# A change to a kernel

A Trainium2 kernel in Tile. Each change is traced through the code before it is run; then its result is given, and at the end why.

## The inputs

From the reference program:

~~~python
D_MODEL = 1024
BATCH = 1
SEQ = 2048
DEPTH = 1
D_INNER = D_MODEL
HEAD_DIM = 64
N_HEADS = D_INNER // HEAD_DIM
N_MIXERS = 2
GRID_W = 64
NA_ROWS = 8
NA_COLS = 16
NA_QBLOCK = 16
NA_KBLOCK = NA_QBLOCK + NA_COLS
DIL_PAIRS = ((128, 1), (512, 4), (2048, 16))
N_DIL_GROUPS = len(DIL_PAIRS)
RMS_EPS = 1e-6
NEG_INF = -1e30
kernel_name = "hybrid_natten_dilated_encoder"
_drawn_inputs = setup_inputs
def setup_inputs(seed: int = 0) -> dict:
    key = jax.random.key(seed)
    ks = jax.random.split(key, 10)
    f32 = jnp.float32
    n_in_a = 4 * D_INNER
    n_in_b = (3 * N_DIL_GROUPS + 1) * D_INNER
    return {
        "x": jax.random.normal(ks[0], (BATCH, SEQ, D_MODEL), f32),
        "norm_0": 1.0 + 0.02 * jax.random.normal(ks[1], (D_MODEL,), f32),
        "w_in_0": jax.random.normal(ks[2], (D_MODEL, n_in_a), f32) * D_MODEL ** -0.5,
        "rpb_0": 0.02 * jax.random.normal(ks[3], (N_HEADS, 2 * NA_ROWS - 1, 2 * NA_COLS - 1), f32),
        "w_out_0": jax.random.normal(ks[4], (D_INNER, D_MODEL), f32) * D_INNER ** -0.5,
        "norm_1": 1.0 + 0.02 * jax.random.normal(ks[5], (D_MODEL,), f32),
        "w_in_1": jax.random.normal(ks[6], (D_MODEL, n_in_b), f32) * D_MODEL ** -0.5,
        "w_out_1": jax.random.normal(ks[7], (D_INNER, D_MODEL), f32) * D_INNER ** -0.5,
        "norm_f": 1.0 + 0.02 * jax.random.normal(ks[8], (D_MODEL,), f32),
    }
def setup_inputs(seed=0):
    import zlib
    import numpy as np
    out = dict(_drawn_inputs(seed))
    spreads = {}
    factors = {'norm_0': 8.0, 'rpb_0': 24.106, 'norm_f': 8.985}
    for name, (base, spread) in spreads.items():
        noise = np.random.default_rng([zlib.crc32(name.encode()), seed]).standard_normal(out[name].shape)
        drawn = base * np.exp(spread * noise) if base else spread * noise
        out[name] = __import__('jax').numpy.asarray(drawn.astype(out[name].dtype))
    for name, factor in factors.items():
        out[name] = (out[name] * factor).astype(out[name].dtype)
    return out
~~~

## The kernel

This version passes the check below. Parts that the changes do not touch are left out, as marked.

~~~python
from contextlib import ExitStack
import numpy as np
import concourse.bass as bass
import concourse.tile as tile
from concourse import mybir
from concourse._compat import with_exitstack
from concourse.masks import make_identity
F32 = mybir.dt.float32
F32R = mybir.dt.float32r
BF16 = mybir.dt.bfloat16
I32 = mybir.dt.int32
AF = mybir.ActivationFunctionType
OP = mybir.AluOpType
PSUM = bass.MemoryType.PSUM
DRAM = bass.MemoryType.DRAM
S, D, H, HD = 2048, 1024, 16, 64
ROWS, GW, KH, KW = 32, 64, 8, 16
NK = D // 128
NU = 4 * D // 256
NP = H // 2
# ... lines 21 to 34 left out
MASK_ALL = sum(sum(n) for n in MASK_N[:2])
LAST_ALL = sum(MASK_N[2])
KINDS = {"q": 0, "k": 4, "v": 8, "g": 12}
def mask_table():
    out = []
    for t, (u0, u1) in enumerate(TYPE_ROWS):
        T = (0, 1, 3)[t]
        for c, (v0, v1) in enumerate(TYPE_COLS):
            C = (0, 1, 3)[c]
            half, qr, col, strip, kr, kc = np.ogrid[:2, T * 8:T * 8 + 8, :8, :(v1 - v0) // 8, T * 8 + u0:T * 8 + u1, :8]
            qc = C * 16 + half * 8 + col
            kc = C * 16 + v0 + strip * 8 + kc
            rs = np.clip(qr - KH // 2, 0, ROWS - KH)
            cs = np.clip(qc - KW // 2, 0, GW - KW)
            ok = (kr >= rs) & (kr < rs + KH) & (kc >= cs) & (kc < cs + KW)
            out.append(np.where(ok, 0.0, NEG).astype(np.float32).reshape(128, -1))
    return np.concatenate(out, axis=1)
def strips(C):
    out = []
    for s in range(KEY_COLS[C][0] // 8, KEY_COLS[C][1] // 8):
        halves = [h for h in range(2) if abs(2 * C + h - s) <= 1]
        out.append((s, s - KEY_COLS[C][0] // 8, halves[0] * 64, len(halves) * 64))
    return out
@with_exitstack
def build(ctx, tc, x, xr, xt, wg, rpb, last, w_out, n0, nf, masks, out):
    nc = tc.nc
# ... lines 61 to 68 stand in the diff
    def pool(name, bufs):
        p = ctx.enter_context(tc.tile_pool(name=name, bufs=bufs))
        return lambda shape, dt, nm: p.tile(shape, dt, name=nm, tag=name)
    one = ctx.enter_context(tc.tile_pool(name="one", bufs=1))
    xs = pool("xs", 32)
    wp = pool("wp", 8)
    raw = pool("raw", 6)
    kp = pool("kp", 4)
    qp = pool("qp", 2)
# ... lines 78 to 93 left out
    lp = pool("lp", 1)
    ev = pool("ev", 8)
    rbp = pool("rbp", 3)
    tiny = ctx.enter_context(tc.tile_pool(name="tiny", bufs=6))
    banks = ctx.enter_context(tc.tile_pool(name="banks", bufs=8, space=PSUM))
    def bank(n, name):
        return banks.tile([128, n], F32, name=name, tag="bank")
    z = ev([128, 512], BF16, "z")
    nc.vector.memset(z, 0.0)
    zp = bank(512, "zp")
    for _ in range(8):
        nc.tensor.matmul(zp, z[:, :128], z, start=True, stop=True)
    ident = one.tile([128, 128], F32, name="ident")
    make_identity(nc, ident)
    ones = one.tile([128, 128], F32, name="ones")
# ... lines 109 to 114 stand in the diff
    def rsqrt(y, m, n):
        h = tiny.tile([128, 8], I32, name="h")[:, :n]
        a = tiny.tile([128, 8], F32, name="a")[:, :n]
        nc.vector.tensor_scalar(h, m.bitcast(I32), 1, None, op0=OP.arith_shift_right)
        nc.vector.tensor_scalar(y.bitcast(I32), h, -1, 0x5F3759DF, op0=OP.mult, op1=OP.add)
        for _ in range(3):
            nc.vector.tensor_tensor(a, y, y, OP.mult)
            nc.vector.scalar_tensor_tensor(a, a, -0.5, m, op0=OP.mult, op1=OP.mult)
            nc.vector.scalar_tensor_tensor(y, a, 1.5, y, op0=OP.add, op1=OP.mult)
    MK = []
    def load_masks():
        MK.append(mkp([128, MASK_ALL], BF16, "mk"))
# ... lines 127 to 131 left out
    def load_item(it):
        kind, a, b = it
        t = raws[it] = raw([128, 512], F32, "raw")
        asked_at[it] = clock[0]
        if kind == "x":
            nc.sync.dma_start(t, xt[a * 128:(a + 1) * 128, b * 512:(b + 1) * 512])
        elif kind == "w":
# ... lines 139 to 141 left out
    def use_item(it):
        kind, a, b = it
        state["event"] = clock[0]
        t = raws.pop(it)
        if kind == "x":
            normed("x%d1" % (a // 4 + 1), b, a % 4, t)
            split_to(hh[a, b], hl[a, b], t, None)
        elif kind == "w":
            u, ph = a
            if KINDS["v"] <= u < KINDS["g"]:
# ... lines 152 to 156 left out
                s = slice(u % 2 * 256, u % 2 * 256 + 256)
# ... lines 158 to 161 left out
            nc.scalar.activation(h, t, AF.Copy)
            nc.vector.tensor_tensor(l, t, h.bitcast(F32), OP.subtract)
        else:
            h, l = xs([128, 512], F32R, "woh"), xs([128, 512], F32R, "wol")
            woh[a, b], wol[a, b] = h, l
            nc.scalar.activation(h, t, AF.Copy)
            nc.vector.tensor_tensor(l, t, h.bitcast(F32), OP.subtract)
# ... lines 169 to 172 left out
            rows[c] = tiny.tile([128, 8], F32, name="ss")
        i = 2 * (t % 4) + half
        nc.scalar.activation(tile_, tile_, AF.Square, accum_out=rows[c][:, i:i + 1])
    def stats(c):
        ss = rows.pop(c)
        m = tiny.tile([128, 8], F32, name="m")[:, :4]
# ... lines 179 to 184 stand in the diff
        for i in range(4):
            nc.vector.tensor_scalar(dg[:, i * 128:(i + 1) * 128], ident, rt[:, 4 * c + i:4 * c + i + 1], None,
                                    op0=OP.mult)
        dgs[c] = h, l = ev([128, 512], F32R, "dgh"), ev([128, 512], F32R, "dgl")
        nc.scalar.activation(h, dg, AF.Copy)
        nc.vector.tensor_tensor(l, dg, h.bitcast(F32), OP.subtract)
    def spread_rstd(c):
# ... lines 192 to 196 left out
        if c < 2:
            nc.scalar.activation(lay("k", rb[c]), of("k", p), AF.Copy)
        else:
            nc.scalar.activation(rb[c], p, AF.Copy)
    def reorder_rstd(c):
        t = rbp([128, 512], F32, "rb")
        nc.scalar.activation(t.rearrange("p (s r c) -> p s r c", r=8, c=8),
                             rb[c].rearrange("p (r s c) -> p s r c", s=8, c=8), AF.Copy)
# ... lines 205 to 211 left out
    for n, (k, j, ph, c) in enumerate(halves):
# ... lines 213 to 217 left out
    for n, (k, j, ph, c) in enumerate(halves):
# ... lines 219 to 225 left out
    clock = [0.0]
    freed = set()
    state = dict(used=0, loaded=0, half=-1, done_halves=0, event=0.0)
    def may_use(it):
        kind, a, b = it
# ... lines 231 to 245 left out
    quiet = [False]
    def consume(n, asked=False, turn=False):
        for _ in range(n):
            load_ahead()
            if attending[0] and not asked and not turn:
                return
            if state["used"] == len(items) or not may_use(items[state["used"]]):
                return
            if attending[0] and clock[0] - asked_at[items[state["used"]]] < 32 and not asked:
                return
            it = items[state["used"]]
            state["used"] += 1
            use_item(it)
    def need(it):
        while it in items[state["used"]:]:
            before = state["used"]
            consume(1, True)
            assert state["used"] > before, (it, items[state["used"]])
    def of(kind, t):
        return t.rearrange("p (r c s) -> p r s c", c=8, s=8) if kind == "k" else t.rearrange("p (n s) -> p s n", s=8)
    def lay(kind, t):
        return t.rearrange("p (r s c) -> p r s c", s=8, c=8) if kind == "k" else t.rearrange("p (s n) -> p s n", s=8)
    later = []
    def store(key, lag, f):
        n = len(later)
        while n and later[n - 1][0] > clock[0] + lag:
            n -= 1
        later.insert(n, (clock[0] + lag, key, f))
    def due(n):
        clock[0] += n
        while later and later[0][0] <= clock[0]:
            later.pop(0)[2]()
    written = set()
    def must(*keys):
        assert all(k in written for k in keys), keys
        for n in range(len(later) - 1, -1, -1):
            if later[n][1] in keys:
# ... lines 283 to 285 left out
    def evac(kind, hp, c, p, then):
        tmp = ev([128, 512], F32, "tmp")
        nc.vector.tensor_tensor(lay(kind, tmp), of(kind, p), lay(kind, rb[c]), OP.mult)
        then.append(lambda: give(kind, hp, c, tmp))
    def give(kind, hp, c, t, bank_=False):
        while sum(e[1][0] in "kqg" for e in later) > 1:
            later.pop(0)[2]()
        s = slice(c * 512, c * 512 + 512)
        written.add((kind, hp, c))
        to, at = (lambda o: lay(kind, o), of(kind, t)) if bank_ else (lambda o: o, t)
        if kind == "g":
            sg = ev([128, 512], F32, "sg")
            nc.scalar.activation(to(sg), at, AF.Tanh, scale=0.5)
# ... lines 299 to 316 stand in the diff
            if k in (1, 4, 7):
                consume(1)
            b = 2 * a + k // 4
            cols = slice(k % 4 * 128, k % 4 * 128 + 128)
            need(("w", w, b))
            need(("x", k, c))
            nc.tensor.matmul(p, wh[w, b][:, cols], hh[k, c], start=(k == 0), stop=False)
            yield 1
            nc.tensor.matmul(p, wh[w, b][:, cols], hl[k, c], start=False, stop=False)
            yield 1
            nc.tensor.matmul(p, wl[w, b][:, cols], hh[k, c], start=False, stop=(k == NK - 1))
            if k % 4 == 3 and n == last_use["w", w]:
                freed.add((*w, b))
            yield 1
# ... lines 331 to 337 stand in the diff
    order7 = (1, 6, 2, 7, 5, 4, 3)
    uses = {1: ("A11", "B11"), 2: ("A12", "B21"), 3: ("S4", "B22"), 4: ("A22", "T4"),
            5: ("S1", "T1"), 6: ("S2", "T2"), 7: ("S3", "T3")}
    quarter = {"A11": 0, "A12": 1, "A21": 2, "A22": 3}
    def seven_products(us, c0, X1, also):
        seq = [(n, P) for n in range(len(us)) for P in order7]
        last = len(us) - 1
        A, F, B, U = {}, {}, {}, {}
        made = [0]
        def load_w(n, f):
            A[n, f] = raw([128, 512], F32, "raw")
# ... lines 349 to 351 left out
        def form(n, P):
            src = A[n, uses[P][0]]
            F[n, P] = t = wp([128, 2, 512], F32R, "f")
            nc.scalar.activation(t[:, 0], src, AF.Copy)
            nc.vector.tensor_tensor(t[:, 1], src, t[:, 0].bitcast(F32), OP.subtract)
        def sum_(n, f):
            a, b, o = {"S1": ("A21", "A22", OP.add), "S2": ("S1", "A11", OP.subtract),
                       "S3": ("A11", "A21", OP.subtract), "S4": ("A12", "S2", OP.subtract)}[f]
            A[n, f] = xp([128, 512], F32, "s") if f in ("S1", "S2") else A[n, {"S3": "A21", "S4": "A12"}[f]]
            nc.vector.tensor_tensor(A[n, f], A[n, a], A[n, b], o)
        def product(n, P):
# ... lines 363 to 367 left out
            for k in range(4):
                c = slice(k * 128, k * 128 + 128)
# ... lines 370 to 374 left out
        def keep(n):
            kind = us[n][0]
            U[n, 1] = ep([128, 512], F32, "p1")
            nc.scalar.activation(lay(kind, U[n, 1]), of(kind, B[n, 1]), AF.Copy)
        def add(n, i, P):
            kind = us[n][0]
            U[n, i] = xp([128, 512], F32, "u")
            nc.vector.tensor_tensor(lay(kind, U[n, i]), of(kind, B[n, P]), lay(kind, U[n, 1]), OP.add)
        def out_(n, a, c, P, u, then):
            kind, j = us[n]
# ... lines 385 to 402 left out
        def run():
            then = []
            for i, (n, P) in enumerate(seq):
                product(n, P)
                kind, j = us[n]
                now, then = then, []
                if P == 1:
                    keep(n)
                elif P == 6:
                    add(n, "2", 6)
                elif P == 2:
                    if c0 == 0:
                        evac(kind, 2 * j, c0, B[n, 2], then)
                    else:
                        then.append(lambda kind=kind, j=j, p=B[n, 2]: give(kind, 2 * j, c0, p, True))
                elif P == 7:
                    add(n, "3", 7)
                elif P == 5:
                    out_(n, 1, c0 + 1, 5, U[n, "3"], then)
                elif P == 4:
                    out_(n, 1, c0, 4, U[n, 1], then)
                elif P == 3:
                    out_(n, 0, c0 + 1, 3, U[n, "2"], then)
                for f in now:
# ... lines 427 to 435 left out
    def load_x(c0, f, k, to, cols=slice(0, 512)):
        r, c = int(f[1]) - 1, int(f[2]) - 1 + c0
        nc.sync.dma_start(to[:, cols], xt[(4 * r + k) * 128:(4 * r + k + 1) * 128, c * 512 + cols.start:c * 512 + cols.stop])
    def normed(f, c, k, t):
        nc.vector.scalar_tensor_tensor(t, t, gain(f, k), rb[c], op0=OP.mult, op1=OP.mult)
    def split_to(h, l, t, scale):
        if scale is None:
            nc.scalar.activation(h, t, AF.Copy)
            nc.vector.tensor_tensor(l, t, h.bitcast(F32), OP.subtract)
        else:
            nc.scalar.activation(h, t, AF.Copy, scale=scale)
            nc.vector.scalar_tensor_tensor(l, t, scale, h.bitcast(F32), op0=OP.mult, op1=OP.subtract)
    VR, W = {}, {}
    def load_v0(u, a, b, t=None, cols=slice(0, 512), by=nc.sync):
        key = u, a, b
        if key not in VR:
# ... lines 452 to 464 stand in the diff
                del VR[u, a, b]
    ps = {}
    def values_of(X1, u, ts, ks):
        for t in ts:
            if ks[0] == 0:
                ps[t] = bank(512, "pv")
        for k in ks:
            x = X1["B%d%d" % (k // 4 + 1, ts[0] // 4 % 2 + 1)][k % 4]
            h, l = W[u, k // 2][0][:, k % 2], W[u, k // 2][1][:, k % 2]
            for m, (a, b) in enumerate(((x[0], h), (x[0], l), (x[1], h))):
                for t in ts:
                    o = slice(t % 4 * 128, t % 4 * 128 + 128)
# ... lines 477 to 483 left out
    def stage_one():
# ... lines 485 to 488 left out
        land = {f: [p([128, n], F32, "land")[:, :512] for _ in range(4)]
                for f, p, n in (("x12", kp, 960), ("x22", xp, 512), ("x11", vh, 512))}
        sixth = sixths()
        land["x21"] = [spot[:, k] for k in range(3)] + [lp([128, 512], F32, "land")]
        slots = [(mp, 512)] * 6 + [(qp, 512)] * 2 + [(sp, 512)] * 2 + sixth[:2] + [(vh, 512)] * 4
        slots += sixth[2:] + [(kp, 960)] * 4
        def load(f, k):
            load_x(0, f, k, land[f][k])
        def split(f, t, k, scale=None):
            if f == "T1":
                X1.setdefault(f, []).append((xs([128, 512], F32R, "h"), xs([128, 512], F32R, "l")))
            elif f[0] == "T":
                X1.setdefault(f, []).append((place_of(slots.pop(0)), place_of(slots.pop(0))))
            split_to(*X1[f][k], t, scale and gain(scale, k))
# ... lines 503 to 510 left out
        def also(n, i):
# ... lines 512 to 542 left out
            if n == 0:
                if i == 0:
                    for a, b in ((0, 0), (1, 0), (0, 1)):
                        load_v0(0, a, b)
                    X2["B11"] = [(xs([128, 512], F32R, "h"), xs([128, 512], F32R, "l")) for _ in range(4)]
                    for k in (0, 1):
                        split_to(*X2["B11"][k], L2["x11"][k], None)
                elif i == 1:
                    for a, b in ((1, 1), (0, 2), (1, 2)):
                        load_v0(0, a, b)
                    for k in (2, 3):
                        split_to(*X2["B11"][k], L2["x11"][k], None)
                    split_v(0, 0, 0)
                    split_v(0, 1, 0)
                elif i == 2:
                    X2["B21"] = [(xs([128, 512], F32R, "h"), xs([128, 512], F32R, "l")) for _ in range(4)]
                    split_v(0, 0, 1)
                elif i == 3:
                    split_v(0, 1, 1)
# ... lines 562 to 564 left out
                    for a in range(2):
                        load_v0(0, a, 3)
                elif i in (4, 5):
                    for k in (0, 1) if i == 4 else (2, 3):
                        split_to(*X2["B21"][k], L2["x21"][k], None)
                    if i == 5:
                        split_v(0, 0, 2)
                        split_v(0, 1, 2)
# ... lines 573 to 575 left out
        parts_ = slice(0, 256), slice(256, 512)
        load_v0(0, 0, 0, cols=parts_[0], by=nc.scalar)
        load_x(0, "x11", 0, land["x11"][0], parts_[0])
        nc.scalar.activation(onesr, ones, AF.Copy)
        load_v0(0, 1, 0, cols=parts_[0])
        load_x(0, "x11", 0, land["x11"][0], parts_[1])
        load_v0(0, 0, 0, cols=parts_[1])
# ... lines 583 to 592 stand in the diff
        load_rows(*halves_of(0)[:6])
        for k in range(4):
            load("x22", k)
        for k in range(NK):
            if k == 0:
                for h in range(2):
# ... lines 599 to 605 stand in the diff
                split_v(0, 0, 0, (1,))
                split_v(0, 1, 0, (1,))
            elif k % 2 == 0:
                split_v(0, 0, k // 2)
                split_v(0, 1, k // 2)
            f = "x%d1" % (k // 4 + 1)
            split("B" + f[1:], land[f][k % 4], k % 4, f)
            values_of(X1, 0, (0, 1, 2, 3), (k,))
        for k in range(4):
            split("B12", land["x12"][k], k, "x12")
        square_rows(*halves_of(0)[:6])
        load_rows(*halves_of(0)[6:])
        for a, b in ((0, 0), (1, 0), (0, 1), (1, 1)):
            load_v0(1, a, b)
        values_of(X1, 0, (4, 5), range(4))
        for k in range(4):
            split("B22", land["x22"][k], k, "x22")
# ... lines 623 to 630 left out
        for a, b in ((0, 2), (1, 2), (0, 3), (1, 3)):
            load_v0(1, a, b, ev([128, 512], F32, "raw") if b == 3 else None)
        for b in range(4):
            values_of(X1, 0, (6, 7), (2 * b, 2 * b + 1))
            if b == 0:
                split_v(1, 0, 0)
                split_v(1, 1, 0)
# ... lines 638 to 641 left out
            else:
                split_v(1, 0, b)
                split_v(1, 1, b)
        for k in range(4):
            y = ev([128, 512], F32, "y")
            a, b, c = land["x11"][k], land["x12"][k], land["x22"][k]
            nc.scalar.activation(y, b, AF.Copy, scale=gain("x12", k))
            nc.vector.tensor_tensor(b, b, a, OP.subtract)
# ... lines 650 to 665 left out
        def t1(*ks):
            return lambda: [split("T1", land["x12"][k], k, "x11") for k in ks]
# ... lines 668 to 687 left out
    def stage_two():
# ... lines 689 to 693 left out
        slots = {"T2": [(mp, 512)] * 4 + [(kp, 960)] * 4,
                 "T3": [(sp, 512)] * 2 + sixth[:5] + [(lp, 512)],
                 "T4": [(vh, 512)] * 4 + [(mp, 512)] * 2 + [sixth[5], (qp, 512)]}
        def also(n, i):
            if n == 0:
# ... lines 699 to 701 left out
                elif i == 1:
                    load_e(0, xp)[1]()
                    load_masks()
                if i in (1, 2, 3, 4):
                    consume(1)
                if i == 5:
                    consume(2)
# ... lines 709 to 718 stand in the diff
                values_of(X2, u, ts, (2 * b, 2 * b + 1))
                if b < len(do):
                    do[b]()
        def both(*fs):
            return lambda: [f() for f in fs]
        def block(f, x, *ks):
            def g():
                if f not in X2:
                    X2[f] = [(xs([128, 512], F32R, "h"), xs([128, 512], F32R, "l")) for _ in range(4)]
                for k in ks:
                    normed(f, 3, k, x[k])
                    split_to(*X2[f][k], x[k], None)
            return g
        def w(u, b):
            return lambda: [split_v(u, a, b) for a in range(2)]
        def lw(u, *bs):
            return lambda: [load_v0(u, a, b) for b in bs for a in range(2)]
        def v(u, *ts):
            return lambda: [evac_v(u, t, ps[t]) for t in ts]
        def t123(*ks):
            def g():
                for k in ks:
                    a, b, c = x11[k], x12[k], x22[k]
                    nc.vector.tensor_tensor(c, c, b, OP.subtract)
                    nc.vector.tensor_tensor(b, b, a, OP.subtract)
                    nc.vector.tensor_tensor(a, a, c, OP.add)
            return g
        def t4(*ks):
            def g():
                for k in ks:
                    nc.vector.tensor_tensor(x21[k], x21[k], x11[k], OP.subtract)
            return g
        def form(f, x, *ks):
            def g():
                for k in ks:
                    h, l = (place_of(a) for a in slots[f][2 * k:2 * k + 2])
                    X2.setdefault(f, []).append((h, l))
                    split_to(h, l, x[k], None)
            return g
        def t1(*ks):
            def g():
                for k in ks:
                    split_to(*X2["B12"][k], x12[k], None)
# ... lines 762 to 770 left out
        pair(1, (14,), both(v(1, 13), form("T3", x22, 0)), form("T3", x22, 1))
        pair(1, (15,), both(v(1, 14), lambda: ahead(-9, -1)), form("T3", x22, 2), form("T3", x22, 3))
        pair(1, (8,), both(v(1, 15), lambda: ahead(-8, -1)), t1(0), t1(1), lambda: ahead(-7, -1))
        pair(1, (9,), both(v(1, 8), t1(2)), t1(3), lambda: ahead(-6, -1), form("T4", x21, 0))
        pair(1, (10,), both(v(1, 9), form("T4", x21, 1)), form("T4", x21, 2), form("T4", x21, 3))
        pair(1, (11,), both(v(1, 10), lambda: ahead(-5)), lambda: ahead(-4), both(lambda: ahead(-3), lambda: ahead(-2)),
             both(lambda: ahead(-1), v(1, 11)))
# ... lines 778 to 783 left out
    def projections():
        for n, (kind, j, ph, c) in enumerate(halves):
            state["half"] = n
            w = (KINDS[kind] + j, ph)
            for a in range(2):
# ... lines 789 to 792 left out
                if n == len(halves) - 1:
# ... lines 794 to 796 left out
                    else:
                        store(("og0",), 9, lambda: split_og(0))
                consume(1)
                p = yield from group(w, a, c, n)
                state["event"] = clock[0]
                give(kind, 2 * j + a, c, p, True)
            state["done_halves"] = n + 1
    KT, VT, QT, EM, SG, E = {}, {}, {}, {}, {}, {}
    LAST, stored_at = {}, {}
    order = [(p, 0) for p in range(NP)] + [(p, T) for p in range(NP) for T in (1, 2)] + [(p, 3) for p in range(NP)]
    pairs = [(p, T, (h, h + 1)) for p, T in order for h in (0, 2)]
    N = len(pairs)
    lastp = {T: p for p, T in order}
    def slot(T, p):
        return 7 if p == lastp[T] else p - (p > lastp[T])
    def width(C):
        return KEY_COLS[C][1] - KEY_COLS[C][0]
    def load_k(p, T):
# ... lines 815 to 836 stand in the diff
        rows = vd[p // 4][p % 4].rearrange("(k s) d -> k s d", s=8)[8 * r0:8 * r1]
        VT[p, T] = t = vp([128, 1024], F32, "vt").rearrange("p (s d) -> p s d", s=8)
        nc.sync.dma_start(t[:8 * (r1 - r0)], rows)
    def load_sg(p, T):
        must(("g", p, T))
        SG[p, T] = sp([128, 512], F32, "sgt")
# ... lines 843 to 849 left out
    def bias(p, ty, cty):
        m0 = sum(sum(n) for n in MASK_N[:ty]) + sum(MASK_N[ty][:cty])
# ... lines 852 to 859 left out
    def load_last(p):
        if p % 2:
            ts = [mp([128, 512], F32, "em") for _ in range(6)]
        else:
            m = mkp([128, 1536], F32, "em")
            e = [ep([128, 512], F32, "em") for _ in range(2)]
            ts = [m[:, :288], m[:, 288:576], m[:, 576:960], m[:, 960:1344], e[0], e[1]]
        fs = []
        at = 0
        for cty, n in enumerate(MASK_N[2]):
            for s in range(2):
                EM[p, 2, cty, s] = t = ts.pop(0)[:, :n]
                fs.append(lambda t=t, a=at, n=n, s=s: nc.sync.dma_start(t, last[2 * p + s, :, a:a + n]))
            at += n
        return fs
# ... lines 875 to 892 stand in the diff
            n = (r1 - r0) * width(C)
            X[i, C] = [xp([128, 512], F32, f"x{s}")[:, :n] for s in range(2)]
            for s in range(2):
                o = 2 * j + s
                nc.vector.tensor_tensor_reduce(X[i, C][s], pst[s], EM[p, ROW_TYPE[T], COL_TYPE[C], s], -1.0, 1e38,
                                               OP.add, OP.min, st[:, o:o + 1])
            if between and j == 0:
                between()
            for s in range(2):
# ... lines 902 to 914 stand in the diff
        p, T = order[m]
        put, at = {}, [1024, 1024]
        for C in range(4):
            full, part = split(C)
            for b, blk in enumerate(full):
                for s in range(2):
                    for h in range(2):
                        put[C, blk[0], s, h] = C * 256 + b * 128 + s * 64
            for blk in part:
                for s in range(2):
                    h = blk[2] // 64
                    put[C, blk[0], s, h] = at[h]
                    at[h] += 64
        return put
    def turns(m):
        p, T = order[m]
# ... lines 931 to 934 left out
        def copy(b):
            w = (512, 512, 384)[b]
            for h in range(2):
                (nc.vector.tensor_copy if h else lambda o, i_: nc.scalar.activation(o, i_, AF.Copy))(
                    t[:k, h, b * 512:b * 512 + w], banks_[b, h][:k, :w])
        for b in range(2):
# ... lines 941 to 945 left out
            for C in (2 * b, 2 * b + 1):
                full, part = split(C)
                for blks in (full, part):
                    for blk in blks:
                        for s in range(2):
                            for h in range(2):
                                if (C, blk[0], s, h) in put:
                                    lists[h].append((put[C, blk[0], s, h], C, s, blk[1] * k))
            for h in range(2):
                lists[h].sort()
            for n in range(max(len(l) for l in lists)):
                for h in range(2):
                    if n < len(lists[h]):
                        o, C, s, at = lists[h][n]
# ... lines 960 to 964 left out
    def values(i):
        p, T, cs = pairs[i]
        k = 8 * (KEY_ROWS[T][1] - KEY_ROWS[T][0])
        put = places(i // 2)
        if cs[0] == 0:
            O[p, T] = bank(512, "o")
        o = O[p, T]
        vt = VT[p, T]
        t = PT[i // 2]
        for C in cs:
            X.pop((i, C))
            full, part = split(C)
            for b, (strip, _, q0, nq) in enumerate(full + part):
                for s in range(2):
                    h = slice(q0 // 64, (q0 + nq) // 64)
                    at = put[C, strip, s, h.start]
                    to = o[s * 64:s * 64 + 64, C * 128 + q0:C * 128 + q0 + nq]
                    nc.tensor.matmul(to.rearrange("d (h q) -> d h q", q=64) if nq > 64 else to,
                                     vt[:k, strip, s * 64:s * 64 + 64], t[:k, h, at:at + 64] if nq > 64 else t[:k, h.start, at:at + 64],
                                     start=b == 0, stop=b == len(full + part) - 1, skip_group_check=True)
        if cs[1] == 3:
            del VT[p, T]
            og = ev([128, 512], F32, "og")
            nc.vector.tensor_tensor(og, o, SG.pop((p, T)), OP.mult)
            def keep():
                nc.sync.dma_start(ogd[T][:, :, slot(T, p)], og.rearrange("p (i q) -> p i q", i=4))
                written.add(("og", p, T))
                stored_at[p, T] = clock[0]
            def direct():
                t = lp([128, 512], F32R, "last")
                LAST[T] = h, l = t[:, :256], t[:, 256:]
                nc.scalar.activation(h, og[:, :256], AF.Copy)
                nc.vector.tensor_tensor(l, og[:, :256], h.bitcast(F32), OP.subtract)
            if T == 3 and p == lastp[T]:
                store(("last", T), 2, direct)
            store(("og", p, T), 4, keep)
    late = {}
# ... lines 1002 to 1007 left out
    RES, G, Y = {}, {}, {}
    tiles = S // 128
    def parts(n):
        T, i = divmod(n, 4)
        return NK - 1 if T == 3 and i < 2 else NK
    def og_ready(n):
        T = n // 4
        return all(("og", p, T) in written and clock[0] - stored_at[p, T] >= 12 for p in range(NP)
                   if slot(T, p) < parts(n))
    def whole(n):
        return parts(n) == NK or n // 4 in LAST
    def load_og(n):
        T, i = divmod(n, 4)
        must(*[("og", p, T) for p in range(NP) if slot(T, p) < parts(n)])
        G[n] = t = wp([128, NK, 128], F32, "ograw")
# ... lines 1023 to 1026 left out
    def split_og(n):
        t = G[n]
        state["event"] = clock[0]
        h, l = wp([128, NK, 128], F32R, "gh"), wp([128, NK, 128], F32R, "gl")
        for j in range(2):
            s = slice(4 * j, min(4 * j + 4, parts(n)))
            nc.scalar.activation(h[:, s], t[:, s], AF.Copy)
            nc.vector.tensor_tensor(l[:, s], t[:, s], h[:, s].bitcast(F32), OP.subtract)
        G[n] = [(h[:, i], l[:, i]) for i in range(parts(n))]
        if parts(n) < NK:
            q = slice(n % 4 * 128, n % 4 * 128 + 128)
            G[n].append((LAST[n // 4][0][:, q], LAST[n // 4][1][:, q]))
    squared = [0]
    def add_rows(n, j, ps):
# ... lines 1041 to 1044 left out
        y, st = (raw if j else ev)([128, 512], F32, "y"), Y[n][1]
        Y[n][0].append(y)
        if n == tiles - 1:
# ... lines 1048 to 1050 left out
            for k, s in enumerate(cut):
                to = st[:, (j if k == 0 else 5):(j if k == 0 else 5) + 1]
# ... lines 1053 to 1056 left out
            else:
                nc.vector.tensor_scalar(st[:, 7:8], st[:, 1:2], st[:, 6:7], None, op0=OP.add)
            w = (raw if j else ev)([128, 512], F32, "yw")
            nc.vector.scalar_tensor_tensor(w, y, 0.5 ** 0.5 / NF_SCALE, late["nf"][j], op0=OP.mult, op1=OP.mult)
# ... lines 1061 to 1064 left out
        def square():
            nc.scalar.activation(xr, y, AF.Square, scale=0.5 ** 0.5, accum_out=st[:, j:j + 1])
            squared[0] += 1
        store(("y", n, j), 5, square)
    def finish(n):
        y, st = Y[n]
        h, r, a = st[:, 2:3], st[:, 3:4], st[:, 4:5]
        def root():
            if n == tiles - 1:
                nc.scalar.activation(h, st[:, 5:6], AF.Sqrt, bias=st[:, 7:8], scale=1.0)
                nc.vector.reciprocal(r, h)
                return
            nc.vector.tensor_scalar(h, st[:, 0:1], st[:, 1:2], 0.5 * D * EPS, op0=OP.add, op1=OP.add)
            nc.vector.tensor_scalar(a.bitcast(I32), h.bitcast(I32), 1, None, op0=OP.arith_shift_right)
            nc.vector.tensor_scalar(r.bitcast(I32), a.bitcast(I32), -1, 0x5EDFFFF9, op0=OP.mult, op1=OP.add)
            nc.vector.scalar_tensor_tensor(a, r, h, r, op0=OP.mult, op1=OP.mult)
            nc.vector.scalar_tensor_tensor(r, a, 0.5 * ROOT[1], r, op0=OP.subtract, op1=OP.mult)
            nc.vector.scalar_tensor_tensor(a, r, h, r, op0=OP.mult, op1=OP.mult)
            nc.vector.scalar_tensor_tensor(a, a, 10 / (3 * ROOT_K), a, op0=OP.subtract, op1=OP.mult)
            nc.vector.scalar_tensor_tensor(r, a, 5 / ROOT_K ** 2, r, op0=OP.add, op1=OP.mult)
        def scale():
            if n == tiles - 1:
                nc.scalar.activation(y[0], y[0], AF.Copy, scale=r)
                nc.vector.tensor_scalar(y[1], y[1], r, None, op0=OP.mult)
            else:
                for j in range(2):
                    nc.vector.scalar_tensor_tensor(y[j], y[j], r, late["nf"][j], op0=OP.mult, op1=OP.mult)
        def send():
            for j in range(2):
                (nc.scalar if n == tiles - 1 and j == 0 else nc.sync).dma_start(
                    out[n * 128:n * 128 + 128, 512 * j:512 * j + 512], y[j])
        if ended[0]:
            store(("y", n), 12, root)
            store(("y", n), 24, scale)
            store(("y", n), 44, send)
# ... lines 1100 to 1105 stand in the diff
            _, n, root, scale, send = roots.pop(0)
            root()
            store(("y", n), 9, scale)
            store(("y", n), 27, send)
    turns_ = [(0, 0), (1, 0), (2, 0), (0, 1), (1, 1), (2, 1)] + [(n, j) for n in range(3, tiles) for j in range(2)]
    place = {}
# ... lines 1112 to 1119 stand in the diff
        def ahead(k, i=0):
# ... lines 1121 to 1133 stand in the diff
            while n >= ready["loaded"]:
                ahead(k)
                if n >= ready["loaded"]:
                    yield None
            while n >= ready["split"]:
                while not whole(ready["split"]):
                    yield None
                split_og(ready["split"])
                ready["split"] += 1
            p = bank(512, "po")
            who = {slot(n // 4, q): q for q in range(NP)}
            for i in range(NK):
                gh, gl = G[n][i]
                q = who[i]
                while (q, j) not in woh:
                    consume(1, True)
                if k < 6 and i % 2 == 0:
                    consume(1)
# ... lines 1152 to 1158 left out
            while k >= ready["res"]:
                more_rows()
            add_rows(n, j, p)
            if j == 1:
                del G[n]
                finish(n)
    cycles = len(order)
# ... lines 1166 to 1171 left out
    amount += [(96 * (12 - len(units_two)) + 546 - sum(amount) - first - end_of_it) / (cycles - 25)] * (cycles - 25) + [end_of_it]
# ... lines 1173 to 1176 left out
    def feed(n, calm=0):
        credit[0] += n
        while credit[0] > 0 or credit[0] > -calm_debt and clock[0] - state["event"] < calm:
            if alive[0]:
                got = next(fill, None)
                if got is None:
                    alive[0] = False
                    continue
            else:
                got = next(outs, None)
                if got is None:
# ... lines 1188 to 1192 left out
    def later_loads(fs, lag, step):
        for k, f in enumerate(fs):
            store(("load",), lag + k * step, f)
    def all_loads():
        while any(e[1][0] == "load" for e in later):
            later.pop(0)[2]()
    def next_sums(m):
        return next((n for n in range(m + 1, cycles) if order[n][1] < 2), None)
    def begin(m):
        all_loads()
        quiet[0] = False
        if m >= 1:
            later_loads([lambda: load_sg(*order[m - 1])], 1, 0)
        if m < cycles:
# ... lines 1207 to 1223 stand in the diff
        if (p, ty, 0, 0) not in EM:
            for cty in range(3):
                bias(p, ty, cty)
            quiet[0] = False
    stage_one()
    stage_two()
    attending[0] = True
    for m in range(cycles + 1):
        a = amount[m]
# ... lines 1233 to 1251 stand in the diff
                feed(a * 0.12)
        else:
            feed(a * 0.45)
        feed(a * 0.2, 8)
        if m:
            turns(m - 1)
        if m == cycles:
            all_loads()
            feed(6)
        else:
            scores(2 * m)
            if m == 0:
                for _ in range(2):
                    consume(1, turn=True)
                    feed(first / 2)
            scores(2 * m + 1, lambda: normalise(2 * m))
# ... lines 1268 to 1273 stand in the diff
                f()
    ended[0] = quiet[0] = True
    store(("roots",), 8, run_roots)
    while next(outs, 0) != 0:
        due(1)
    due(1e9)
def kernel(**inputs):
# ... lines 1281 to 1283 left out
    x = np.asarray(inputs["x"]).reshape(S, D)
    xp = x.reshape(4, 8, 8, 8, D).transpose(0, 2, 1, 3, 4).reshape(S, D)
    xc = x.reshape(ROWS, 8, 8, D).transpose(0, 2, 1, 3).reshape(S, D)
# ... lines 1287 to 1293 left out
    last, at = [], MASK_ALL
    for (v0, v1), n in zip(TYPE_COLS, MASK_N[2]):
        t = spread.reshape(H, 128, 15, 32)[:, :, u0 + 4:u1 + 4, v0 + 8:v1 + 8]
        t = t.reshape(H, 128, u1 - u0, (v1 - v0) // 8, 8).transpose(0, 1, 3, 2, 4).reshape(H, 128, n)
        last.append(np.where(masks[:, at:at + n] == 0, t, np.float32(NEG)))
        at += n
# ... lines 1300 to 1315 left out
    args = [nc.dram_tensor(f"in_{n}_dram", a.shape, mybir.dt.from_np(a.dtype), kind="ExternalInput").ap()
            for n, a in arrays.items()]
    args.append(nc.dram_tensor("out_0_dram", (S, D), F32, kind="ExternalOutput").ap())
# ... lines 1319 to 1323 left out
~~~

## The check

Each version is built for the chip and then run in the instruction-level simulator with its race detector on. The run must end, and the outputs must be finite and agree with the reference within bounds. A version can fail by a data race, a semaphore race, a deadlock, NaN or inf, wrong values, a read of memory that it has not written, or a refusal by the build. The simulator fills memory that was never written with NaN and refuses most reads of bytes that still belong to an earlier tile. Tile gives a tile its slot at its first write; tiles of one tag take their slots in the order in which the code first writes them, while other ready work may be reordered; a deadlock over slots is found when the kernel is built. The race detector takes semaphore waits and drains, with what follows from them, as order. Queue order serves between TensorE's matmuls and transposes, except in the row-tile case below; on another engine it does not order a compute instruction's write after an earlier compute instruction's read, whatever the distance. It also counts as data races, when nothing orders them, two engines on one PSUM bank and 32-partition quadrant, reads included; two matmuls from different row tiles of one tiling mode into one bank and quadrant; and two Pool instructions in which different Q7 cores both read or both write the same 16 partitions, the cores being counted from each operand's start partition. A wait on an engine's compute instruction covers its earlier compute instructions. Most reads of SBUF or PSUM bytes last written under another tensor's name are refused, padding included.

## Change 1, to the kernel above

~~~diff
--- before.py
+++ after.py
@@ -61,8 +61,7 @@
     ctx.enter_context(tc.manual_schedule())
     dram = ctx.enter_context(tc.tile_pool(name="dram", bufs=1, space=DRAM))
     qd = [dram.tile([128, S], F32, name=f"qd{p}") for p in range(NP)]
-    k_hi = [dram.tile([128, S], F32, name=f"k_hi{p}") for p in range(NP)]
-    k_lo = [dram.tile([128, S], F32, name=f"k_lo{p}") for p in range(NP)]
+    kd = [dram.tile([128, S], F32, name=f"kd{p}") for p in range(NP)]
     sgd = [dram.tile([128, S], F32, name=f"sgd{p}") for p in range(NP)]
     vd = [dram.tile([4, S, 128], F32, name=f"vd{u}") for u in range(2)]
     ogd = [dram.tile([128, 4, NP, 128], F32, name=f"ogd{T}") for T in range(4)]
@@ -109,6 +108,7 @@
     nc.vector.memset(ones, 1.0)
     onesr = one.tile([128, 128], F32R, name="onesr")
     rt = one.tile([128, 16], F32, name="rt")
+    rth = one.tile([128, 8], F32, name="rth")
     g0 = one.tile([128, NK], F32, name="g0")
     accs = [one.tile([128, 512], F32, name=f"acc{i}") for i in range(2)]
     nc.scalar.dma_start(g0, n0)
@@ -179,6 +179,8 @@
         nc.vector.tensor_tensor(m, ss[:, 0:8:2], ss[:, 1:8:2], OP.add)
         nc.vector.tensor_scalar(m, m, 1.0 / D, EPS, op0=OP.mult, op1=OP.add)
         rsqrt(rt[:, 4 * c:4 * c + 4], m, 4)
+        if c < 2:
+            nc.vector.tensor_scalar(rth[:, 4 * c:4 * c + 4], rt[:, 4 * c:4 * c + 4], 0.5, None, op0=OP.mult)
     dgs = {}
     def diagonal(c):
         dg = ev([128, 512], F32, "dg")
@@ -299,18 +301,12 @@
             nc.vector.scalar_tensor_tensor(to(sg), to(sg), 1.0, at, op0=OP.add, op1=OP.mult)
             store(("g", hp, c), 12, lambda: nc.sync.dma_start(sgd[hp][:, s], sg))
             return
-        if kind == "q":
-            if bank_:
-                t = ev([128, 512], F32, "q")
-                nc.scalar.activation(to(t), at, AF.Copy)
-            store(("q", hp, c), 12, lambda: nc.sync.dma_start(qd[hp][:, s], t))
-            return
-        hi = ev([128, 512], F32R, "hi")
-        lo = ev([128, 512], F32R, "lo")
-        nc.scalar.activation(to(hi), at, AF.Copy)
-        nc.vector.tensor_tensor(to(lo), at, to(hi.bitcast(F32)), OP.subtract)
-        store(("k", hp, c), 12, lambda: (nc.sync.dma_start(k_hi[hp][:, s], hi.bitcast(F32)),
-                                         nc.sync.dma_start(k_lo[hp][:, s], lo.bitcast(F32))))
+        if bank_:
+            t = ev([128, 512], F32, kind)
+            nc.scalar.activation(to(t), at, AF.Copy, scale=HD ** -0.5 if kind == "q" else 1.0)
+        elif kind == "q":
+            nc.scalar.activation(t, t, AF.Copy, scale=HD ** -0.5)
+        store((kind, hp, c), 12, lambda: nc.sync.dma_start((qd if kind == "q" else kd)[hp][:, s], t))
     def group(w, a, c, n):
         p = bank(512, "pp")
         for k in range(NK):
@@ -331,7 +327,7 @@
         return p
     def evac_v(u, t, p):
         v = ev([128, 512], F32, "v")
-        nc.scalar.activation(v, p, AF.Copy, scale=rt[:, t:t + 1] if t < 8 else 1.0)
+        nc.scalar.activation(v, p, AF.Copy, scale=rth[:, t:t + 1] if t < 8 else 0.5)
         dst = vd[u].rearrange("h n d -> n h d")[t * 128:t * 128 + 128]
         written.add(("v", u, t))
         store(("v", u, t), 8, lambda: nc.sync.dma_start(dst, v.rearrange("p (h d) -> p h d", h=4)))
@@ -452,13 +448,16 @@
             VR[key] = t or raw([128, 512], F32, "raw")
         o = 512 * b
         by.dma_start(VR[key][:, cols], wg[KINDS["v"] + 2 * u + a, :, o + cols.start:o + cols.stop])
-    def split_v(u, a, b, ks=(0, 1)):
+    def split_v(u, a, b, ks=(0, 1), by=None):
         t = VR[u, a, b].rearrange("p (k c) -> p k c", c=256)
         if a == 0 and ks[0] == 0:
             W[u, b] = wp([128, 2, 512], F32R, "wh"), wp([128, 2, 512], F32R, "wl")
         s, k = slice(a * 256, a * 256 + 256), slice(ks[0], ks[-1] + 1)
         h, l = W[u, b][0][:, k, s], W[u, b][1][:, k, s]
-        nc.scalar.activation(h, t[:, k], AF.Copy)
+        if by is None:
+            nc.scalar.activation(h, t[:, k], AF.Copy)
+        else:
+            by.tensor_copy(h, t[:, k])
         nc.vector.tensor_tensor(l, t[:, k], h.bitcast(F32), OP.subtract)
         if (a, ks[-1]) == (1, 1):
             for a in range(2):
@@ -583,10 +582,13 @@
         load_v0(0, 1, 0, cols=parts_[1])
         load("x11", 1)
         for b in (1, 2, 3):
-            for a in range(2):
-                load_v0(0, a, b, ev([128, 512], F32, "raw") if b == 3 else None)
-            for k in (2 * b, 2 * b + 1):
-                load("x%d1" % (k // 4 + 1), k % 4)
+            for j in range(2):
+                for a in range(2):
+                    if b == 1:
+                        load_v0(0, a, b, cols=parts_[j])
+                    elif j == 0:
+                        load_v0(0, a, b, ev([128, 512], F32, "raw") if b == 3 else None)
+                load("x%d1" % (b // 2 + 1), (2 * b + j) % 4)
         for k in range(4):
             load("x12", k)
         halves_of = lambda c: [(4 * c + t, j) for t in range(4) for j in range(2)]
@@ -599,7 +601,7 @@
                     split_to(*(t[:, parts_[h]] for t in X1["B11"][0]), land["x11"][0][:, parts_[h]], gain("x11", 0))
                     if h == 0:
                         split_v(0, 0, 0, (0,))
-                        split_v(0, 1, 0, (0,))
+                        split_v(0, 1, 0, (0,), nc.vector)
                     values_of(X1, 0, (2 * h, 2 * h + 1), (0,))
                 continue
             elif k == 1:
@@ -709,10 +711,8 @@
                 if i in (4, 5):
                     bias(0, 0, i - 4)
                 if i == 3:
-                    for f in load_k(0, 0) + [load_q(0, 0)]:
-                        f()
-                if i == 5:
-                    split_q(0, 0)
+                    load_k(0, 0)()
+                    load_q(0, 0)()
         ahead, run = seven_products(units_two, 2, X2, also)
         def pair(u, ts, *do):
             for b in range(4):
@@ -815,22 +815,17 @@
         r0, r1 = KEY_ROWS[T]
         n = (r1 - r0) * GW
         must(*[("k", p, c) for c in range(r0 // 8, (r1 + 7) // 8)])
-        KT[p, T] = []
-        def keys(src):
-            t = kp([128, 960], F32R, "kt")
-            KT[p, T].append(t.rearrange("p (r c) -> p r c", c=GW))
-            nc.sync.dma_start(t[:, :n].bitcast(F32), src[p][:, r0 * GW:r1 * GW])
-        return [lambda: keys(k_hi), lambda: keys(k_lo)]
+        def keys():
+            t = kp([128, 960], F32, "kt")
+            KT[p, T] = t.rearrange("p (r c) -> p r c", c=GW)
+            nc.sync.dma_start(t[:, :n], kd[p][:, r0 * GW:r1 * GW])
+        return keys
     def load_q(p, T):
         must(("q", p, T))
         def queries():
-            QT[p, T] = t = lp([128, 512], F32, "qr")
-            nc.sync.dma_start(t, qd[p][:, T * 512:T * 512 + 512])
+            QT[p, T] = qp([128, 512], F32, "q")
+            nc.sync.dma_start(QT[p, T], qd[p][:, T * 512:T * 512 + 512])
         return queries
-    def split_q(p, T):
-        t = QT[p, T]
-        QT[p, T] = h, l = qp([128, 512], F32R, "qh"), qp([128, 512], F32R, "ql")
-        split_to(h, l, t, HD ** -0.5)
     def load_v(p, T):
         r0, r1 = KEY_ROWS[T]
         must(*[("v", p // 4, t) for t in range(r0 // 2, (r1 + 1) // 2)])
@@ -875,18 +870,16 @@
     X, PT, O, ST = {}, {}, {}, {}
     def scores(i, between=None):
         p, T, cs = pairs[i]
-        kh, kl = KT[p, T]
-        qh, ql = QT[p, T]
+        kt, qt = KT[p, T], QT[p, T]
         r0, r1 = KEY_ROWS[T]
         got = []
         for C in cs:
             c0, c1 = KEY_COLS[C]
             qs = slice(C * 128, C * 128 + 128)
             pst = [bank((r1 - r0) * (c1 - c0), f"s{s}") for s in range(2)]
-            for m, (qq, kk) in enumerate(((qh, kh), (qh, kl), (ql, kh))):
-                for s in range(2):
-                    a = slice(s * 64, s * 64 + 64)
-                    nc.tensor.matmul(pst[s], qq[a, qs], kk[a, :r1 - r0, c0:c1].rearrange("p r (s c) -> p s r c", c=8), start=(m == 0), stop=(m == 2))
+            for s in range(2):
+                a = slice(s * 64, s * 64 + 64)
+                nc.tensor.matmul(pst[s], qt[a, qs], kt[a, :r1 - r0, c0:c1].rearrange("p r (s c) -> p s r c", c=8), start=True, stop=True)
             got.append((C, pst))
         ST[i] = st = tiny.tile([128, 12], F32, name="st")
         for j, (C, pst) in enumerate(got):
@@ -902,13 +895,16 @@
                 o = 2 * j + s
                 nc.scalar.activation(X[i, C][s], X[i, C][s], AF.Exp, bias=st[:, o:o + 1], scale=-1.0,
                                      accum_out=st[:, 4 + o:5 + o])
-    def normalise(i):
+    def normalise(i, both=False):
         st = ST.pop(i)
         nc.vector.reciprocal(st[:, 8:12], st[:, 4:8])
         for j, C in enumerate(pairs[i][2]):
             for s in range(2):
                 o = 8 + 2 * j + s
-                nc.gpsimd.tensor_scalar(X[i, C][s], X[i, C][s], st[:, o:o + 1], 0.5, op0=OP.mult, op1=OP.mult)
+                if both and j:
+                    nc.scalar.activation(X[i, C][s], X[i, C][s], AF.Copy, scale=st[:, o:o + 1])
+                else:
+                    nc.gpsimd.tensor_scalar(X[i, C][s], X[i, C][s], st[:, o:o + 1], None, op0=OP.mult)
     def split(C):
         return [b for b in strips(C) if b[3] == 128], [b for b in strips(C) if b[3] == 64]
     def places(m):
@@ -1100,6 +1096,7 @@
         else:
             roots.append((clock[0] + 8, n, root, scale, send))
     roots = []
+    runs = [0]
     ended = [False]
     def run_roots():
         while roots and (roots[0][0] <= clock[0] or ended[0]):
@@ -1112,8 +1109,16 @@
     for k, (n, j) in enumerate(turns_):
         place.setdefault(n, k)
     ready = dict(loaded=2, split=1, res=RES_EARLY)
+    def now():
+        return clock[0] + 26 * runs[0]
+    def split_rows():
+        n = ready["split"]
+        if n < ready["loaded"] and "turn" in ready and place[n] <= ready["turn"] + 3 and now() - late["loaded_at"][n] >= 40 and whole(n):
+            split_og(n)
+            ready["split"] += 1
+            return True
     def outputs():
-        loaded_at = {1: -1e9}
+        loaded_at = late["loaded_at"] = {0: -1e9, 1: -1e9}
         def more_rows():
             load_res(*turns_[ready["res"]])
             ready["res"] += 1
@@ -1121,13 +1126,13 @@
             n = ready["loaded"]
             if n < tiles and place[n] <= k + 4 and og_ready(n):
                 load_og(n)
-                loaded_at[n] = clock[0]
+                loaded_at[n] = now()
                 ready["loaded"] += 1
             if ready["res"] < min(squared[0] + RES_BUFS, k + 3, len(turns_)):
                 more_rows()
             n = ready["split"]
-            near = 2 if quiet[0] else -1
-            if n < ready["loaded"] and place[n] <= k + near and clock[0] - loaded_at[n] >= 28 and whole(n):
+            ready["turn"] = k
+            if ended[0] and n < ready["loaded"] and place[n] <= k + 2 and clock[0] - loaded_at[n] >= 28 and whole(n):
                 split_og(n)
                 ready["split"] += 1
         for k, (n, j) in enumerate(turns_):
@@ -1207,17 +1212,12 @@
             later_loads([lambda: load_v(*order[m])], 4, 0)
         if m + 1 < cycles:
             nx = order[m + 1]
+            later_loads([load_q(*nx), load_k(*nx)], 7, 5)
             if nx[1] == 3:
-                later_loads(load_last(nx[0]), 12, 1.5)
-            later_loads(load_k(*nx), 14 if nx[1] < 3 else 22, 5)
+                later_loads(load_last(nx[0]), 15, 1.5)
         if m == 0:
             bias(0, 0, 2)
             later_loads(load_e(order[1][0]), 5, 3)
-    def middle(m):
-        if 1 <= m < cycles:
-            split_q(*order[m])
-        if m + 1 < cycles:
-            later_loads([load_q(*order[m + 1])], 1, 0)
     def tables(m):
         p, T = order[m]
         ty = ROW_TYPE[T]
@@ -1233,19 +1233,20 @@
         begin(m)
         feed(a * 0.35)
         if m:
-            normalise(2 * m - 1)
-        middle(m)
+            normalise(2 * m - 1, True)
         if m:
             quiet[0] = True
             for k in range(3):
-                consume(1 + (m == 1), turn=True)
+                if not split_rows():
+                    consume(1 + (m == 1), turn=True)
                 feed(a * 0.11)
                 if k == 1:
                     run_roots()
             if m < cycles:
                 tables(m)
             if quiet[0]:
-                consume(1, turn=True)
+                if not split_rows():
+                    consume(1, turn=True)
                 feed(a * 0.12)
                 quiet[0] = False
             else:
@@ -1268,6 +1269,7 @@
         if m:
             values(2 * m - 2)
             values(2 * m - 1)
+        runs[0] += 1
         n = next_sums(m)
         if 0 < m and n and order[m][1] < 2:
             for f in load_e(order[n][0]):
~~~

### Trace

1. Hunks in order.
- `k_hi`/`k_lo` become one DRAM tile `kd` per pair. `rth` [128, 8] is added, and `stats` fills it for `c < 2`.
- `give`: q is scaled by `HD ** -0.5` before its store, and k is stored whole. The ev tiles `hi` and `lo` go.
- `evac_v` scales by `rth` or 0.5. `split_v` gains `by`.
- First-stage loads are reordered; one `split_v` goes to the vector engine.
- `load_k` takes one `kp` tile, `load_q` goes straight into `qp`, and `split_q` and `middle` go.
- `scores` does one F32 matmul per head. `normalise` drops 0.5 and may use ScalarE.
- `runs`, `now`, `split_rows` and a new split condition in `ahead` are added. `begin` reorders its loads.

2. Is the factor 0.5 kept exactly once? The gate writes `(1 + tanh(x/2)) * x`, twice silu. The old `normalise` multiplied by 0.5; the new one does not. `evac_v` gives 0.5·rstd for t < 8. For t ≥ 8, x was multiplied by `rb` in `normed`, so plain 0.5 replaces 1.0. Values are linear in v, so the product is the same.

3. Who writes `rth` before `evac_v` reads it? `stats(0)` writes columns 0–3 and `stats(1)` columns 4–7, right after `rsqrt` writes the same columns of `rt`, which the old `evac_v` read. Index t runs 0..7, inside [128, 8]. Both are Tile tensors, so the read waits on the write.

4. Is q scaled once? With `bank_`, the activation writes a new `t` with 1/8; without it, `t` is scaled in place. `split_q`, which held the other 1/8, is gone. `at` is formed from the old `t` before `t` is rebound, and the lambda reads the final `t`. For k the scale is 1.0, or `tmp`, already in strip layout, is stored. Each output column is written and `kd[p]` is stored under key ("k", hp, c), on which `must` in `load_k` acts.

5. Is the F32 matmul legal? `qt[a, qs]` is 64 partitions by 128 columns; `kt` is an F32 strip view of the same shape as before. Outputs `pst[0]` and `pst[1]` are separate banks, so row tiles at partitions 0 and 64 do not meet in a bank. `start=True, stop=True` on one matmul per bank clears the bits and overwrites. Both operands are F32, neither mixed with F32R, and the product is no less exact than the three-term sum.

6. Are `qp` slots enough (2)? Stage one's two uses end before stage two's products. T4's last block takes one `qp` slot, read by product 4 at i = 5. `load_q(0, 0)` at i = 3 takes the other. In `begin(0)`, `load_q(1, 0)` takes T4's slot, released by earlier matmuls. At a middle cycle m = 10, QT of 10 is held and QT of 9 was last read in `scores` of m = 9. Two slots suffice.

7. `kp` (4): T2 held all four, read by product 6 at i = 1. For its `kp` slot `load_k(0, 0)` at i = 3 waits only on earlier matmuls. After that one tile per cycle is used instead of two. `lp` loses its "qr" user, which only relaxes it.

8. Does the earlier `must(("q", ...))` in `begin` assert? It now runs before the first `feed(a * 0.35)` of the cycle rather than after. `must` on k already ran in `begin`. The `halves` list that orders the projections is left out, so this cannot be settled from print.

9. First-stage loads: for b = 1, j = 0 and 1, four half loads fill columns 0–255 and 256–511 of both tiles; `VR[key]` is made once. For b = 2, 3 the j == 0 branch loads whole tiles. The x index `(2 * b + j) % 4` with row `b // 2 + 1` gives x11 2, 3, then x21 0..3. All k of 2..7 are covered. `split_v(0, 1, 0, (0,), nc.vector)` reads SBUF and writes an F32R half, then subtracts on the same engine; Tile adds the wait which the Trainium skill's VectorE page requires for a same-engine read after write.

10. `normalise(…, True)`: for j = 1 ScalarE multiplies X in place by a [128, 1] scale. Its input comes from the Exp activation and its scale from `reciprocal`; Tile orders both. The Pool form with one scalar touches SBUF only.

11. `split_rows`: is `wp` (8 slots) large enough? Places are n = 0:0, 1:1, 2:2, 3:6, 4:8. The load rule is `place[n] <= k + 4`, so raw 3 arrives at k = 2. The split rule is `place[n] <= turn + 3`, so n = 3 may split at turn 3, which is (0, 1). Live then: gh/gl of 0, 1, 2 (6), raw 3 (7), gh 3 (8), gl 3 (9). The ninth must take the slot of gh 0 or gl 0, last read by turn 3's own matmuls.

12. Is that wait a cycle? The DVE write of gl 3 waits for matmuls issued later. The next `feed` calls issue those, reading gh 0, `woh` and an already allocated "po" bank, which need nothing later from DVE. All of a cycle's feeds (0.35 + 0.33 + 0.12 + 0.2) come before `turns(m - 1)`. If turn 3 ends before that point, the wait is met. If it crosses it, `values` needs DVE copies queued behind gl 3, and PE would not reach turn 3's end.

13. Which phase occurs? `now() - loaded_at >= 40` with 26 per cycle makes n = 3 eligible around the start of turn 3. The position of turn 3 inside the cycle depends on `amount`, and its computation and lines 1152–1158 are left out. Print alone does not place it.

14. Other turns: at k = 5, gh/gl of 2, 3, 4 and raw 4 make 7. At k = 2n + 1, n, n + 1, n + 2 make 6, plus one raw, 7. At the end `ended` restores the +2 rule. Only turn 3 reaches nine.

15. Are the loads on the sync queue in an unsafe order? q at lag 7, k at 12, `load_last` from 15 on; `all_loads` flushes before the next `begin`. For its slot each waits on readers of an earlier cycle.

16. Weighing: scaling, layout, slots and operands close. The open risk is gl 3 at turn 3 as a ninth `wp` tile; it would be a deadlock only if turn 3 straddles `turns`, which unseen amounts decide. The riskiest new access that closes is `rth` in `evac_v`, closed by the `if c < 2` line in `stats`. The forecast is a narrow pass, with deadlock as the main alternative.

Verdict before the run: it passes the check (chance of passing: 57 in 100).

### Result

The version deadlocked.

~~~text
DeadlockException: Deadlock detected!
Tile gl_8941 (needed by I-8943, InstTensorTensor from kernel.py::1030) is waiting for a slot of tag 'wp' of pool 'wp' (bufs=8); all of that tag's slots are held by gh_8290, gh_8502, gh_8513, gh_8940, gl_8291, gl_8503, gl_8514, ograw_8741.
Tile s0_9057 (needed by I-9059, InstMatmult from kernel.py::882) is waiting for a slot of tag 'bank' of pool 'banks' (bufs=8); all of that tag's slots are held by ph1_8981, ph1_8983, ph1_9009, po_8922, s0_9036, s0_9040, s1_9037, s1_9041.
If the tiles on a line above must be live at the same time, raise bufs= for their tag or give some of them another tag.
  line 1321, in kernel: with tile.TileContext(nc) as tc:
~~~

## Trying a fix

Steps 11 and 12 found it: `gl_8941` is the ninth `wp` tile beside `gh_8940`, `ograw_8741` and three older pairs, while PE stands at `s0_9057`. `split_rows` must count live tiles before splitting; its lead of 3 is harmless at later turns.

~~~diff
--- before.py
+++ after.py
@@ -1114,5 +1114,6 @@
     def split_rows():
         n = ready["split"]
-        if n < ready["loaded"] and "turn" in ready and place[n] <= ready["turn"] + 3 and now() - late["loaded_at"][n] >= 40 and whole(n):
+        held = sum(2 if isinstance(t, list) else 1 for t in G.values())
+        if held <= 6 and n < ready["loaded"] and "turn" in ready and place[n] <= ready["turn"] + 3 and now() - late["loaded_at"][n] >= 40 and whole(n):
             split_og(n)
             ready["split"] += 1
~~~

At turn 3, `G` holds three split entries and one raw one, 7 tiles, so the split is refused and `consume` runs instead. After `del G[0]` it holds 5, or 6 with raw 4, and two more fit in 8. Turns 5 and 7 hold 5 before their splits and keep the lead of 3. The remaining risk is the shifted order of weight loads and some later fault that the deadlock hid, such as another slot wait near the end. Chance of passing: 77 in 100.

The patched version passed the check.

The run confirms that the patched version builds and passes, though it was not run on a chip. The patch cures the fault: the split of row 3 now waits for `del G[0]`, so its pair is allocated when earlier instructions already release enough slots. It gives up only that one early split; the lead of 3 stays elsewhere. The single pass does not show how often the guard refuses.

## Why change 1 failed

Two things decide. Both tiles of a new pair do not fit in the 8 slots of `wp` beside what `G` still holds, and the matmuls of turn 3 that would release a slot are issued only after other work that needs VectorE. The second line of the message shows that work: `s0_9057` in `scores` needs a bank, while `po_8922` is still held and the four older `s0` and `s1` banks are held for `tensor_tensor_reduce` on VectorE, behind the subtraction into `gl_8941`. The count comes from `bufs=8` in the message and from `split_og`, which allocates two tiles per row while the raw tile is live.

Before the change, splits in `ahead` needed `place[n] <= k + 2` at best, so row 3, placed at 6, waited until turn 4, after `del G[0]`.

On a chip. The build stops while the instructions are being ordered, so no program exists and nothing reaches a chip.

The trace in hindsight. Steps 11 and 12 built the cycle correctly. Step 12's "need nothing later from DVE" was not shown, however: a turn calls `consume(1, True)` while `(q, j)` is not in `woh`, and `use_item` writes `wol` with `nc.vector`. The weighing in step 16 went wrong: step 13's "Print alone does not place it" became "a narrow pass", which assumes that turn 3 ends before `turns(m - 1)` with nothing in the printed code to ensure it.

The printed code argued the other way. `split_rows()` runs outside the generator, up to four times per cycle, and its condition tests the turn number, the load's age and `whole(n)`, never free slots or completion of turn 3. After the last call only `feed(a * 0.12)` and `feed(a * 0.2, 8)` precede the transposes. An unguarded ninth tile should have been ranked above a pass.

The trace named no second fault, and the patched version showed none. Step 14's statement that only turn 3 reaches nine agrees with a recount: turn 4 with both raw tiles 3 and 4 gives 4 + 2 + 2 = 8.

To carry over. When a change lets an allocation of a shared tag run earlier than the instructions that free its slots, count the live tiles at the earliest moment the new condition admits. If the count exceeds `bufs`, raise `bufs`, give some of the tiles another tag, or require a printed guard that makes the releasing instructions come before other work needing the blocked engine.
